# A change to a kernel

A Trainium2 kernel in raw Bass. Each change is traced through the code before it is run; then its result is given, and at the end why.

## The inputs

From the reference program:

~~~python
D_MODEL = 1024
BATCH = 1
SEQ = 256
DEPTH = 1
N_META = 16
RMS_EPS = 1e-6
N_HEADS = 16
HEAD_DIM = 64
ATTN_WIDTH = N_HEADS * HEAD_DIM
ROT_DIM = HEAD_DIM // 4
ROPE_THETA = 500000.0
IDX_HEADS = 8
IDX_DIM = 64
IDX_ROT_DIM = IDX_DIM // 4
TOPK_KEYS_MAX = 256
Q_BLOCK = 128
SSM_INNER = 2 * D_MODEL
SSM_HEAD_DIM = 64
SSM_HEADS = SSM_INNER // SSM_HEAD_DIM
SSM_GROUPS = 4
SSM_STATE = 128
CONV_WIDTH = 4
CONV_CH = SSM_INNER + 2 * SSM_GROUPS * SSM_STATE
CHUNK = 128
N_EXPERTS = 32
TOP_K = 4
EXPERT_FF = D_MODEL
SWIGLU_LIMIT = 7.0
SWIGLU_ALPHA = 1.702
N_BRANCH = 2
IN_SPLITS = (ATTN_WIDTH, ATTN_WIDTH, ATTN_WIDTH, IDX_HEADS * IDX_DIM, IDX_DIM, IDX_HEADS, SSM_INNER, SSM_INNER, SSM_GROUPS * SSM_STATE, SSM_GROUPS * SSM_STATE, SSM_HEADS, N_BRANCH * D_MODEL)
IN_WIDTH = sum(IN_SPLITS)
kernel_name = "hybrid_dsa_ssd_moe_block"
_drawn_inputs = setup_inputs
def setup_inputs(seed: int = 0) -> dict:
    key = jax.random.key(seed)
    ks = jax.random.split(key, 21)
    def nrm(k, shape, scale):
        return jax.random.normal(k, shape, jnp.float32) * scale
    dt0 = jnp.exp(jax.random.uniform(ks[6], (DEPTH, SSM_HEADS), jnp.float32) * (math.log(0.1) - math.log(0.001)) + math.log(0.001))
    return {
        'x': nrm(ks[0], (BATCH, SEQ, D_MODEL), 1.0),
        'meta_tokens': nrm(ks[1], (N_META, D_MODEL), 1.0),
        'norm1_g': 1.0 + nrm(ks[2], (DEPTH, D_MODEL), 0.05),
        'w_in': nrm(ks[3], (DEPTH, D_MODEL, IN_WIDTH), D_MODEL ** -0.5),
        'conv_w': nrm(ks[4], (DEPTH, CONV_WIDTH, CONV_CH), CONV_WIDTH ** -0.5),
        'conv_b': nrm(ks[5], (DEPTH, CONV_CH), 0.02),
        'dt_bias': dt0 + jnp.log(-jnp.expm1(-dt0)),
        'a_log': jnp.log(jax.random.uniform(ks[7], (DEPTH, SSM_HEADS), jnp.float32, 1.0, 16.0)),
        'd_skip': 1.0 + nrm(ks[8], (DEPTH, SSM_HEADS), 0.1),
        'ssm_norm_g': 1.0 + nrm(ks[9], (DEPTH, SSM_INNER), 0.05),
        'w_o_attn': nrm(ks[10], (DEPTH, ATTN_WIDTH, D_MODEL), ATTN_WIDTH ** -0.5),
        'w_o_ssm': nrm(ks[11], (DEPTH, SSM_INNER, D_MODEL), SSM_INNER ** -0.5),
        'w_out': nrm(ks[12], (DEPTH, D_MODEL, D_MODEL), D_MODEL ** -0.5),
        'norm2_g': 1.0 + nrm(ks[13], (DEPTH, D_MODEL), 0.05),
        'w_router': nrm(ks[14], (DEPTH, D_MODEL, N_EXPERTS), D_MODEL ** -0.5),
        'b_router': nrm(ks[15], (DEPTH, N_EXPERTS), 0.01),
        'w_gate_up': nrm(ks[16], (DEPTH, N_EXPERTS, D_MODEL, 2 * EXPERT_FF), D_MODEL ** -0.5),
        'b_gate_up': nrm(ks[17], (DEPTH, N_EXPERTS, 2 * EXPERT_FF), 0.02),
        'w_down': nrm(ks[18], (DEPTH, N_EXPERTS, EXPERT_FF, D_MODEL), EXPERT_FF ** -0.5),
        'b_down': nrm(ks[19], (DEPTH, N_EXPERTS, D_MODEL), 0.02),
        'final_g': 1.0 + nrm(ks[20], (D_MODEL,), 0.05),
    }
def setup_inputs(seed=0):
    import zlib
    import numpy as np
    out = dict(_drawn_inputs(seed))
    spreads = {}
    factors = {'b_gate_up': 5.693, 'b_down': 6.619}
    for name, (base, spread) in spreads.items():
        noise = np.random.default_rng([zlib.crc32(name.encode()), seed]).standard_normal(out[name].shape)
        drawn = base * np.exp(spread * noise) if base else spread * noise
        out[name] = jnp.asarray(drawn.astype(out[name].dtype))
    for name, factor in factors.items():
        out[name] = (out[name] * factor).astype(out[name].dtype)
    return out
~~~

## The kernel

This version passes the check below. Parts that the changes do not touch are left out, as marked.

~~~python
import math
import numpy as np
import concourse.bass as bass
from concourse import mybir
F32 = mybir.dt.float32
BF16 = mybir.dt.bfloat16
I32 = mybir.dt.int32
U32 = mybir.dt.uint32
ALU = mybir.AluOpType
ACT = mybir.ActivationFunctionType
AX = mybir.AxisListType
P = 128
D = 1024
SEQ = 256
N_META = 16
T_ALL = N_META + SEQ
RT = SEQ // P
KD = D // P
HEADS, HD = 16, 64
IDX_HEADS = 8
ROT = HD // 4
HALF = ROT // 2
ROPE_THETA = 500000.0
TOPK_KEYS = 64
SSM_INNER = 2 * D
SSM_HEADS = 32
GROUPS = 4
GH = SSM_HEADS // GROUPS
CONV_W = 4
CONV_TILES = (SSM_INNER + 2 * GROUPS * P) // P
EXPERTS = 32
TOP_K = 4
FF = D
LIMIT = 7.0
ALPHA = 1.702
EPS = 1e-6
SLOTS = 64
OVERFLOW_MAX = SEQ * TOP_K // SLOTS
MASKED = -3.0e38
PICKED = -3.3e38
UNROUTED = 1000.0
HELD = {27: [("gu", 0), ("gu", 1)], 28: [("gu", 0)], 29: [("gu", 0)], 30: [("gu", 0), ("dn", 3)], 31: [("gu", 0)]}
LOOPED = min(HELD)
C_Q, C_K, C_V, C_QI = 0, 1024, 2048, 3072
C_KI, C_Z, C_X, C_DT, C_GATE = 3584, 3656, 5704, 8776, 8808
BLOCKS = (["S"] + [f"X{i}" for i in range(6)] + [f"Z{i}" for i in range(4)] + ["QI", "K0", "K1", "V0", "V1", "Q0", "Q1"]
          + ["G2", "G3"] + [f"OS{i}" for i in range(4)] + ["G0", "G1", "OA0", "OA1", "WO0", "WO1"])
GATE_ORDER = (2, 3, 0, 1)
PAIRS = HEADS // 2
NB = {name: n for n, name in enumerate(BLOCKS)}
RING = 5
NORM_ORDER = (0, RT, 1)
K_ORDER = (1, 0) + tuple(range(2, KD))
SLOT = KD * 512
S_COLS = KD * 104
GU_PARTS = 2
DN_PARTS = 1
def constants():
    part = np.arange(P)[:, None]
    free = np.arange(P)[None, :]
    inv = np.exp(np.float32(-math.log(ROPE_THETA)) * np.arange(HALF, dtype=np.float32) / np.float32(HALF)).astype(np.float32)
    ang = np.arange(T_ALL, dtype=np.float32)[:, None] * inv[None, :]
    table = np.concatenate([np.cos(ang), np.sin(ang)], axis=1).astype(np.float32)
    rope = np.zeros((P, 3, ROT), np.float32)
    rope[:, 0] = table[N_META:N_META + P]
    rope[:, 1] = table[N_META + P:]
    rope[:N_META, 2] = table[:N_META]
    block = np.arange(1, 4)[:, None]
    parts = {
        "ident": (part == free),
        "tri_le": (part <= free),
        "tri_lt": (part < free),
        "ones": np.ones((P, P)),
        "slots": np.tile((SLOTS * np.arange(4)[:, None] + free % SLOTS).reshape(1, -1), (P, 1)),
        "causal": (free <= part),
        "causal_neg": np.where(free <= part, 0.0, MASKED),
        "experts": np.tile(np.arange(EXPERTS), (P, 1)),
        "row_expert": part % EXPERTS,
        "rope": rope.reshape(P, -1),
        "codes": np.tile((EXPERTS * block + np.arange(EXPERTS)[None, :]).reshape(1, -1), (P, 1)),
        "thresholds": np.tile((SLOTS * block + 0 * np.arange(EXPERTS)[None, :]).reshape(1, -1), (P, 1)),
        "turns": np.tile(np.arange(OVERFLOW_MAX), (P, 1)),
    }
    at, where = 0, {}
    for name, a in parts.items():
        where[name] = (at, at + a.shape[1])
        at += a.shape[1]
    return np.concatenate([a.astype(np.float32) for a in parts.values()], axis=1), where
def build(nc, x, meta_tokens, norm1_g, w_small, w_blocks, conv_w, conv_b, dt_bias, a_log, d_skip, ssm_norm_g,
          norm2_g, w_router, b_router, w_gate_up, b_gate_up, w_down, b_down, final_g, out):
    table, where = constants()
    const_dram = nc.inline_tensor(table, name="const_table")
    def mem(name, cols, dt=F32):
        return nc.alloc_sbuf_tensor(name, [P, cols], dt)
    const = mem("const", table.shape[1])
    def cst(name):
        return const[:, where[name][0]:where[name][1]]
    ident, tri_le, tri_lt, ones = cst("ident"), cst("tri_le"), cst("tri_lt"), cst("ones")
    slots = cst("slots").rearrange("p (b s) -> p b s", b=4)
    rope_tab = cst("rope").rearrange("p (t c) -> p t c", t=3)
    weights = mem("weights", (RING + 1) * SLOT)
    last_slot = weights[:, RING * SLOT:]
    hrow = mem("hrow", RT * D)[:, :].rearrange("p (t d) -> p t d", t=RT)
    cols1 = mem("cols1", P)
    cols2 = mem("cols2", 24)
    small_t = mem("small", 3 * 104)
    small = small_t[:, :].rearrange("p (t c) -> p t c", t=3)
    stat = mem("stat", 64)
    hnT = mem("hnT", KD * T_ALL)[:, :].rearrange("p (k t) -> p k t", k=KD)
# ... lines 110 to 114 left out
    g1_col = [cols1[:, 120 + k:121 + k] for k in range(KD)]
    ssmg_cols = cols2[:, 0:16]
    g2_cols = cols2[:, 16:24]
    def carver(region, start=0):
        at = [start]
        def carve(n):
            at[0] += n
            assert at[0] <= region.shape[1], (at[0], region.shape)
            return region[:, at[0] - n:at[0]]
        return carve
    def split(ap, a):
        return ap.rearrange("p (a b) -> p a b", a=a)
    early = ssmT.rearrange("p k t -> p (k t)")
    xn = split(early[:, 0:3 * D], 3)
    rows1 = early[:, 3 * D:3 * D + P]
    rows2 = early[:, 3 * D + P:3 * D + 2 * P]
    bias_raw = early[0:EXPERTS, 0:2 * FF]
    bias_part16 = early[0:EXPERTS, 2 * FF:3 * FF].bitcast(BF16)
    carve = carver(arena)
    xbcT = split(carve(CONV_TILES * T_ALL), CONV_TILES)
    hmeta = carve(D)
    conv_acc = split(carve(3 * T_ALL), 3)
    bc = split(carve(3 * 32), 3)
    dt_x, dt_n, dt_e, dt_l, dtv, adt, wdec = (split(carve(96), 3) for _ in range(7))
# ... lines 139 to 158 left out
    carve = carver(arena)
# ... lines 160 to 181 left out
    carve = carver(arena)
# ... lines 183 to 197 left out
    flags, seq = carve(96), carve(96)
# ... lines 199 to 228 left out
    PS = nc.alloc_psum_tensor("ps", [P, 8, 512], F32)
    def bank(i):
        return PS[:, i, :]
    def wslot(name):
        n = NB[name] % RING
        return split(weights[:, n * SLOT:n * SLOT + (S_COLS if name == "S" else SLOT)], KD)
    gu_chunk = [split(weights[:, 0:4 * SLOT], KD)[:, k, :] for k in range(KD)]
    dn_chunk = [weights[:, 4 * SLOT + D * k:4 * SLOT + D * (k + 1)] for k in range(4)] \
        + [last_slot[:, D * k:D * (k + 1)] for k in range(4)]
    def sem(name):
        return nc.alloc_semaphore(name)
    const_in, rows_in, vec_in, late_in = sem("const_in"), sem("rows_in"), sem("vec_in"), sem("late_in")
    x_in = [sem(f"x_in{t}") for t in range(RT + 1)]
    slot_in = [sem(f"slot_in{i}") for i in range(RING)]
    cols_ps, cols_ok = sem("cols_ps"), sem("cols_ok")
    sq1, rstd1, xn_ok, xnT_ps, hnT_ok = sem("sq1"), sem("rstd1"), sem("xn_ok"), sem("xnT_ps"), sem("hnT_ok")
    small_ps, small_ok = sem("small_ps"), sem("small_ok")
    zeroed = sem("zeroed")
    dt_dve, dt_act, acs_ps = sem("dt_dve"), sem("dt_act"), sem("acs_ps")
    conv_ps, conv_ok, xbc_ok = sem("conv_ps"), sem("conv_ok"), sem("xbc_ok")
    dve_chain, act_chain, pool_chain = sem("dve_chain"), sem("act_chain"), sem("pool_chain")
# ... lines 250 to 281 left out
    codes_ok, sq3, root3, rstd3, out_ok, out_in = sem("codes_ok"), sem("sq3"), sem("root3"), sem("rstd3"), sem("out_ok"), sem("out_in")
    def loaded(eng, name):
        n = NB[name]
        eng.wait_ge(slot_in[n % RING], 16 * (n // RING + 1))
    def used_up(name):
        i = int(name[-1]) if name[-1].isdigit() else 0
        return {"S": (small_ps, 1), "X": (conv_ps, 4 * i + 4), "Z": (z_ps, 2 * i + 2), "K": (kmeta_ps, 1), "V": (kmeta_ps, 1),
                "Q": (proj_ps, 2 if name == "QI" else 12 + 2 * i), "G": (gate_ps, 2 * (GATE_ORDER.index(i) if name[0] == "G" else 0) + 2), "OS": (os_ps, 2 * i + 2),
                "OA": (oa_ps, 3 + i), "WO": (wo_ps, i + 3)}[name if name == "S" else name[:-1]]
    def real(t):
        return slice(N_META + P * t, N_META + P * t + P)
    block = nc.Block()
    with block:
        @block.sync
        def _(sp):
            for t in NORM_ORDER:
                if t < RT:
                    sp.dma_start(hrow[:, t, :], x[0, P * t:P * t + P, :]).then_inc(x_in[t], 16)
                else:
                    sp.dma_start(hmeta[0:N_META, :], meta_tokens).then_inc(x_in[t], 16)
            sp.dma_start(rows1[96:120, :], conv_b[0].rearrange("(j p) -> j p", p=P)).then_inc(rows_in, 16)
            sp.dma_start(rows1[120:128, :], norm1_g[0].rearrange("(j p) -> j p", p=P)).then_inc(rows_in, 16)
            sp.dma_start(rows2[0:16, :], ssm_norm_g[0].rearrange("(j p) -> j p", p=P)).then_inc(rows_in, 16)
            sp.dma_start(rows2[16:24, :], norm2_g[0].rearrange("(j p) -> j p", p=P)).then_inc(rows_in, 16)
            for i, v in enumerate((dt_bias, a_log, d_skip)):
                sp.dma_start(bc[:, i, :], v[0].partition_broadcast(P)).then_inc(vec_in, 16)
            def load_held(keys):
                for e, kind, i in keys:
                    if kind == "gu":
                        at = FF * 2 * (i % 4)
                        sp.dma_start(held[e, kind, i][0], w_gate_up[e, i // 4, :, at:at + 2 * FF]).then_inc(held_in[e, kind, i], 16)
                    else:
                        for part, kk in zip(held[e, kind, i], (2 * i, 2 * i + 1)):
                            sp.dma_start(part, w_down[e, 0, :, D * kk:D * kk + D]).then_inc(held_in[e, kind, i], 16)
            def load_down(e, i, cols=slice(0, 2 * SLOT)):
                dst = weights[:, 4 * SLOT + cols.start:4 * SLOT + cols.stop]
                sp.dma_start(dst, w_down[bass.ds(e, 1), i, :, cols].rearrange("e p n -> (e p) n")).then_inc(dn_in[i], 16)
            def load_gate_up(e, i, cols=slice(0, 2 * SLOT)):
                dst = weights[:, 2 * SLOT * i + cols.start:2 * SLOT * i + cols.stop]
                sp.dma_start(dst, w_gate_up[bass.ds(e, 1), i, :, cols].rearrange("e p n -> (e p) n")).then_inc(gu_in[i], 16)
            lower, upper = slice(0, SLOT), slice(SLOT, 2 * SLOT)
            for n, name in enumerate(BLOCKS):
                if name == "X0":
                    sp.wait_ge(rows_in, 80)
                if name == "WO0":
                    sp.wait_ge(pv_ps, PAIRS)
                    sp.dma_start(w_r, w_router[0].rearrange("(k p) n -> p k n", p=P)).then_inc(late_in, 16)
                    sp.dma_start(br_bc, b_router[0].partition_broadcast(P)).then_inc(late_in, 16)
                    sp.dma_start(bdn[0:EXPERTS, :], b_down[0]).then_inc(late_in, 16)
                    sp.dma_start(gf_bc, final_g.partition_broadcast(P)).then_inc(late_in, 16)
                    load_down(0, 0, upper)
                    load_held(held_gu[0:3])
                if n >= RING:
                    sp.wait_ge(*used_up(BLOCKS[n - RING]))
                if name == "X4":
                    sp.wait_ge(hnT_ok, KD)
                    sp.dma_start(bias_raw, b_gate_up[0]).then_inc(bias_in, 16)
                if name == "S":
                    sp.dma_start(weights[:, 0:S_COLS], w_small).then_inc(slot_in[0], 16)
                else:
                    at = n % RING * SLOT
                    sp.dma_start(weights[:, at:at + SLOT], w_blocks[n - 1]).then_inc(slot_in[n % RING], 16)
            def load_expert(u, e, peeled=False):
                def kept_out(v, kind, kk):
                    return peeled and (("gu", kk) if kind == "gu" else ("dn", kk // 2)) in HELD.get(v, [])
                def wanted(v, kind, i, per):
                    return [kk for kk in range(per * i, per * i + per) if not kept_out(v, kind, kk)]
# ... lines 349 to 396 left out
        def _(pool):
            def per_head(v):
                return v.unsqueeze(2).broadcast_to([v.shape[0], GH, HD])
            pool.wait_ge(bias_in, 16)
            for i in range(3):
                pool.tensor_copy(bias_part16, bias_raw).then_inc(bias_part, 1)
                pool.wait_ge(bias_part, 2 * i + 1)
                pool.tensor_copy(bias_parts[EXPERTS * i:EXPERTS * i + EXPERTS, :], bias_part16)
                pool.tensor_tensor(bias_raw, bias_raw, bias_part16, ALU.subtract).then_inc(bias_part, 1)
                pool.wait_ge(bias_part, 2 * i + 2)
            pool.wait_ge(vec_in, 48)
            pool.wait_ge(dt_dve, 5)
            for g in range(GROUPS):
                hs = slice(GH * g, GH * g + GH)
                for t in range(RT):
                    pool.wait_ge(xrow_ok, 3 * g + t + 1)
                    if g:
                        pool.wait_ge(yd_ps, 2 * g)
                        pool.wait_ge(y_ok, 2 * g)
                    pool.tensor_tensor(xdt[:, t].rearrange("p (h e) -> p h e", h=GH), xr[:, t].rearrange("p (h e) -> p h e", h=GH),
                                       per_head(dtv[:, t, hs]), ALU.mult).then_inc(pool_x, 1)
                    pool.tensor_tensor(xsk[:, t].rearrange("p (h e) -> p h e", h=GH), xr[:, t].rearrange("p (h e) -> p h e", h=GH),
                                       per_head(bc[:, 2, hs]), ALU.mult).then_inc(pool_x, 1)
                    if t == 0:
                        if g:
                            pool.wait_ge(state_ps, 2 * g)
                        pool.tensor_tensor(xdec.rearrange("p (h e) -> p h e", h=GH), xr[:, t].rearrange("p (h e) -> p h e", h=GH),
                                           per_head(wdec[:, 0, hs]), ALU.mult).then_inc(pool_x, 1)
                pool.wait_ge(xrow_ok, 3 * g + 3)
                pool.tensor_tensor(xmdec[0:N_META].rearrange("p (h e) -> p h e", h=GH), xm[0:N_META].rearrange("p (h e) -> p h e", h=GH),
                                   per_head(wdec[0:N_META, 2, hs]), ALU.mult).then_inc(pool_x, 1)
        @block.tensor
        def _(pe):
            def turn(dst, src):
                return pe.transpose(dst, src, ident[0:src.shape[0], 0:src.shape[0]])
            pe.wait_ge(const_in, 16)
            pe.wait_ge(rows_in, 80)
            turn(bank(0)[:, 0:P], rows1)
            turn(bank(0)[:, P:P + 24], rows2[0:24, :]).then_inc(cols_ps, 1)
            pe.wait_ge(cols_ok, 1)
            for i, t in enumerate(NORM_ORDER):
                pe.wait_ge(xn_ok, i + 1)
                for k in K_ORDER:
                    mm = turn(bank(k)[:, real(t) if t < RT else slice(0, N_META)], xn[0:P if t < RT else N_META, t, P * k:P * k + P])
                    if i == len(NORM_ORDER) - 1:
                        mm.then_inc(xnT_ps, 1)
            def small_proj():
                loaded(pe, "S")
                for t in range(3):
                    rows = real(t) if t < 2 else slice(0, N_META)
                    m = P if t < 2 else N_META
                    for k in range(KD):
                        mm = pe.matmul(bank(0)[0:m, 104 * t:104 * t + 104], hnT[:, k, rows], wslot("S")[:, k, 0:104],
                                       start=(k == 0), stop=(k == KD - 1))
                mm.then_inc(small_ps, 1)
            for j in range(CONV_TILES):
                name = f"X{j // 4}"
                if j % 4 == 0:
                    loaded(pe, name)
                if j >= 7:
                    pe.wait_ge(conv_ok, j - 6)
                for i, k in enumerate(K_ORDER):
                    if j == 0:
                        pe.wait_ge(hnT_ok, i + 1)
                    mm = pe.matmul(bank(1 + j % 7)[:, 0:T_ALL], wslot(name)[:, k, P * (j % 4):P * (j % 4) + P], hnT[:, k, :],
                                   start=(i == 0), stop=(i == KD - 1))
                mm.then_inc(conv_ps, 1)
                if j == 0:
                    small_proj()
                if j == 9:
                    pe.wait_ge(dt_dve, 3)
                    pe.wait_ge(small_ok, 1)
                    for t in range(3):
                        n = P if t < 2 else N_META
# ... lines 471 to 573 left out
            def at(i):
                return slice(P * i, P * i + P)
# ... lines 576 to 582 left out
            def turn_keys(ks):
                for k in ks:
                    turned([(slice(0, N_META), kraw[0:N_META, 2, P * k:P * k + P]), (real(0), kraw[:, 0, P * k:P * k + P]),
                            (real(1), kraw[:, 1, P * k:P * k + P])])
            def turn_queries(k):
                turned([(at(2 * i + t), qraw[:, t, P * (k + i):P * (k + i) + P]) for i in range(2) for t in range(RT)])
# ... lines 589 to 681 left out
            def values(p):
                pe.wait_ge(pT_ok, 2 * p + 2)
                heads_of = [(o, slice(HD * (2 * p + o), HD * (2 * p + o) + HD)) for o in range(2)]
                out_ = [bank(4 + p % 2)[64 * o:64 * o + 64, :] for o in range(2)]
                for o, hc in heads_of:
                    pe.matmul(out_[o][:, 0:SEQ], vraw[:, 0, hc], probT[:, o, 0:SEQ], start=True, stop=False)
                for o, hc in heads_of:
                    pe.matmul(out_[o][:, 0:SEQ], vraw[0:N_META, 2, hc], probT[0:N_META, o, 384:640], start=False, stop=False)
                for o, hc in heads_of:
                    mm = pe.matmul(out_[o][:, P:SEQ], vraw[:, 1, hc], probT[:, o, 256:384], start=False, stop=True)
                mm.then_inc(pv_ps, 1)
# ... lines 693 to 715 left out
            def turn_u(t):
                pe.wait_ge(u_ok, 2 * t + 2)
                for k in range(KD):
                    mm = turn(bank(2 * t + k // 4)[:, at(k % 4)], gates[:, t, P * k:P * k + P])
                mm.then_inc(uT_ps, 1)
# ... lines 721 to 756 left out
            def open_sums(t):
                for c in range(2):
                    mm = pe.matmul(bank(2 * t + c), ident, hrow[:, t, 512 * c:512 * c + 512], start=True, stop=False, skip_group_check=True)
                return mm
# ... lines 761 to 843 left out
            def prepare(u):
                gather(u)
                turn_tokens(u)
                start_bias(u)
# ... lines 848 to 877 left out
        def _(act_e):
            chain = [0]
            def link(ins):
                chain[0] += 1
                ins.then_inc(act_chain, 1)
                act_e.wait_ge(act_chain, chain[0])
            def act_f(o, i, f, **kw):
                return nc.scalar.activation(o, i, f, **kw)
            def copy(o, i):
                return nc.scalar.activation(o, i, ACT.Copy)
            act_e.dma_start(const[:, :], const_dram[:, :]).then_inc(const_in, 16)
            act_e.dma_start(rows1[0:96, :], conv_w[0].rearrange("w (j p) -> (w j) p", p=P)).then_inc(rows_in, 16)
            act_e.wait_ge(zeroed, 2)
            act_f(stat[:, 9:10], stat[:, 8:9], ACT.Sqrt)
            for i, t in enumerate(NORM_ORDER):
                n = P if t < RT else N_META
                src = hrow[:, t, :] if t < RT else hmeta[0:n, :]
                act_e.wait_ge(x_in[t], 16)
                act_f(xn[0:n, t, :], src, ACT.Square, accum_out=stat[0:n, t:t + 1]).then_inc(sq1, 1)
                act_e.wait_ge(sq1, i + 1)
                act_f(stat[0:n, 3 + t:4 + t], stat[0:n, t:t + 1], ACT.Sqrt, scale=1.0 / D, bias=stat[0:n, 8:9]).then_inc(rstd1, 1)
            act_e.wait_ge(small_ps, 1)
            copy(small[:, 0:2, :].rearrange("p t c -> p (t c)"), bank(0)[:, 0:208])
            copy(small[0:N_META, 2, :], bank(0)[0:N_META, 208:312]).then_inc(small_ok, 1)
            act_e.wait_ge(dt_dve, 1)
            link(act_f(dt_e, dt_n, ACT.Exp))
            act_e.wait_ge(vec_in, 48)
            act_f(ea_log, bc[:, 1, :], ACT.Exp)
            act_f(dt_l, dt_e, ACT.Ln, bias=ones[:, 0:1]).then_inc(dt_act, 1)
            for j in range(CONV_TILES):
                act_e.wait_ge(conv_ok, j + 1)
                act_f(xbcT[:, j, :], conv_acc[:, j % 3, :], ACT.Silu, bias=convb_col[j]).then_inc(xbc_ok, 1)
                if j == 11:
                    act_e.wait_ge(acs_ps, 1)
                    copy(acs.rearrange("p a b -> p (a b)"), bank(0)[:, 0:192]).then_inc(dt_act, 1)
            act_e.wait_ge(dt_dve, 4)
            act_e.wait_ge(dt_act, 2)
            act_f(eacs, acs[:, 0:2, :], ACT.Exp)
            act_f(cdec, acs[:, 3, :], ACT.Exp)
            act_f(wdec, wdec, ACT.Exp).then_inc(dt_act, 1)
            def y_square(g, t):
                act_e.wait_ge(y_ok, 2 * g + t + 1)
# ... lines 920 to 946 left out
            def projected(n, d):
                act_e.wait_ge(proj_ps, n + 1)
                copy(d, bank(2 + n % 4)).then_inc(proj_ok, 1)
            def half(v, c, t):
                return v[:, t, 512 * c:512 * c + 512]
            def turned(m, b, d, cols):
                act_e.wait_ge(turn_ps, m + 1)
                copy(d, bank(b)[:, cols]).then_inc(turn_ok, 1)
# ... lines 955 to 959 left out
            def keys_turned(ks):
                for k in ks:
                    turned(3 + k, (6, 7, 0, 1)[k % 4], kT[:, k, :], slice(0, T_ALL))
            def queries_turned(j):
                turned(3 + KD + j, j % 2, qT[:, 2 * j:2 * j + 2, :].rearrange("p k t -> p (k t)"), slice(0, 512))
# ... lines 965 to 995 left out
            def gate_tanh(n):
                b, t = GATE_ORDER[n // 2], n % 2
                act_e.wait_ge(gate_ps, n + 1)
                act_f(gates[:, t, 512 * b:512 * b + 512], bank(6 + t), ACT.Tanh, scale=0.5).then_inc(gate_ok, 1)
# ... lines 1000 to 1011 left out
            def attn_copy(p):
                act_e.wait_ge(pv_ps, p + 1)
                copy(attnT[:, p, :], bank(4 + p % 2)[:, 0:SEQ]).then_inc(attnT_ok, 1)
# ... lines 1015 to 1037 left out
            def square(t, c):
                act_e.wait_ge(h2_ok, 2 * t + c + 1)
                act_f(junk[2 * t + c], hrow[:, t, 512 * c:512 * c + 512], ACT.Square, accum_out=rstat[:, 2 * t + c:2 * t + c + 1]).then_inc(sq2, 1)
            def rows_turned(t):
                act_e.wait_ge(hn2T_ps, t + 1)
                copy(hn2T[:, 4:8, P * t:P * t + P], split(bank(5 + 2 * t), 4)).then_inc(h2T_act, 1)
# ... lines 1044 to 1060 left out
            def tokens_out(u):
                act_e.wait_ge(xrow_ps2, u + 1)
                copy(xrow, bank(6)).then_inc(xrow_sb, 1)
# ... lines 1064 to 1088 left out
            for t in range(RT):
                act_e.wait_ge(*((scat_ps, EXPERTS + 1) if t else (scat_top_ps, EXPERTS)))
                act_f(junk2[t], PS[:, 2 * t:2 * t + 2, :], ACT.Square, accum_out=rstat[:, t:t + 1]).then_inc(sq3, 1)
                act_e.wait_ge(sq3, t + 1)
                act_f(rstat[:, 2 + t:3 + t], rstat[:, t:t + 1], ACT.Sqrt, scale=1.0 / D, bias=stat[:, 8:9]).then_inc(root3, 1)
        @block.vector
        def _(dve):
            V = nc.vector
            chain = [0]
            def link(ins):
                chain[0] += 1
                ins.then_inc(dve_chain, 1)
                dve.wait_ge(dve_chain, chain[0])
            V.memset(small_t[:, 208:312], 0.0).then_inc(zeroed, 1)
            V.memset(stat[:, 8:9], EPS).then_inc(zeroed, 1)
            for i, t in enumerate(NORM_ORDER):
                n = P if t < RT else N_META
                src = hrow[:, t, :] if t < RT else hmeta[0:n, :]
                dve.wait_ge(rstd1, i + 1)
                link(V.reciprocal(stat[0:n, 3 + t:4 + t], stat[0:n, 3 + t:4 + t]))
                V.tensor_scalar(xn[0:n, t, :], src, stat[0:n, 3 + t:4 + t], None, ALU.mult).then_inc(xn_ok, 1)
            dve.wait_ge(cols_ps, 1)
            V.tensor_copy(cols1[:, :], bank(0)[:, 0:P])
            V.tensor_copy(cols2[:, :], bank(0)[:, P:P + 24]).then_inc(cols_ok, 1)
            dve.wait_ge(cols_ok, 1)
            for i, k in enumerate(K_ORDER):
                dve.wait_ge(xnT_ps, i + 1)
                V.tensor_scalar(hnT[:, k, :], bank(k)[:, 0:T_ALL], g1_col[k], None, ALU.mult).then_inc(hnT_ok, 1)
            dve.wait_ge(small_ok, 1)
            dve.wait_ge(vec_in, 48)
            link(V.tensor_tensor(dt_x, small[:, :, 72:104], bc[:, 0, :].unsqueeze(1).broadcast_to([P, 3, 32]), ALU.add))
            V.scalar_tensor_tensor(out=dt_n, in0=dt_x, scalar=-1.0, in1=dt_x, op0=ALU.mult, op1=ALU.min).then_inc(dt_dve, 1)
            def conv(j):
                dve.wait_ge(conv_ps, j + 1)
                if j >= 3:
                    dve.wait_ge(xbc_ok, j - 2)
                ps, ca = bank(1 + j % 7), conv_acc[:, j % 3, :]
                link(V.tensor_scalar(ca, ps[:, 0:T_ALL], conv_col[3][j], None, ALU.mult))
                for back in range(1, CONV_W):
                    i = V.scalar_tensor_tensor(out=ca[:, back:], in0=ps[:, 0:T_ALL - back], scalar=conv_col[3 - back][j],
                                               in1=ca[:, back:], op0=ALU.mult, op1=ALU.add)
                    if back < CONV_W - 1:
                        link(i)
                i.then_inc(conv_ok, 1)
            for j in range(CONV_TILES):
                conv(j)
                if j == 1:
                    dve.wait_ge(dt_act, 1)
                    V.scalar_tensor_tensor(out=dtv, in0=dt_x, scalar=0.0, in1=dt_l, op0=ALU.max, op1=ALU.add).then_inc(dt_dve, 1)
                    dve.wait_ge(dt_dve, 2)
                    V.scalar_tensor_tensor(out=adt, in0=dtv, scalar=-1.0, in1=ea_log.unsqueeze(1).broadcast_to([P, 3, 32]),
                                           op0=ALU.mult, op1=ALU.mult).then_inc(dt_dve, 1)
                if j == 14:
                    dve.wait_ge(dt_act, 2)
                    V.tensor_tensor(wdec, acs[:, 3:6, :], acs[:, 0:3, :], ALU.subtract).then_inc(dt_dve, 1)
            dve.wait_ge(dt_act, 3)
            V.tensor_tensor(wdec, wdec, dtv, ALU.mult).then_inc(dt_dve, 1)
            def per_head(v):
                return v.unsqueeze(2).broadcast_to([P, GH, HD])
            def heads(v):
                return v.rearrange("p (h e) -> p h e", h=GH)
            def decay_args(g, t):
# ... lines 1151 to 1305 left out
            def gated_ssm(t, c):
                dve.wait_ge(os_ps, 4 * c + t + 3)
                g = gates[:, t, D + 512 * c:D + 512 * c + 512]
                V.scalar_tensor_tensor(out=g, in0=g, scalar=1.0, in1=bank(6 + t), op0=ALU.add, op1=ALU.mult).then_inc(os_ok, 1)
# ... lines 1310 to 1322 left out
            for t in range(RT):
                for c in range(2):
# ... lines 1325 to 1328 left out
                    dve.wait_ge(os_ok, 4)
                    V.tensor_tensor(g, g, s1, ALU.add).then_inc(u_ok, 1)
                if t == 0:
                    dve.wait_ge(uT_ps, 1)
                    V.tensor_copy(uT[:, 4:8, 0:P], split(bank(1), 4)).then_inc(uT_dve, 1)
            dve.wait_ge(uT_ps, 2)
            V.tensor_copy(uT[:, 4:8, P:SEQ], split(bank(3), 4)).then_inc(uT_dve, 1)
            def residual(t, c):
                dve.wait_ge(wo_ps, 2 * t + c + 1)
                h = hrow[:, t, 512 * c:512 * c + 512]
                V.scalar_tensor_tensor(out=h, in0=bank(2 * t + c), scalar=0.5, in1=h, op0=ALU.mult, op1=ALU.add).then_inc(h2_ok, 1)
            def rows_turned(t):
                dve.wait_ge(hn2T_ps, t + 1)
                V.tensor_copy(hn2T[:, 0:4, P * t:P * t + P], split(bank(4 + 2 * t), 4)).then_inc(h2T_dve, 1)
            dve.wait_ge(late_in, 64)
            V.tensor_tensor(w_r, w_r, g2_cols.unsqueeze(2).broadcast_to([P, KD, EXPERTS]), ALU.mult).then_inc(wr_ok, 1)
            residual(0, 0)
            residual(0, 1)
# ... lines 1347 to 1382 left out
            def slot_ids(b):
                return slots[:, 0, :] if b is None else slots[:, bass.ds(b, 1), :].rearrange("p b s -> p (b s)")
# ... lines 1385 to 1446 left out
            for t in range(RT):
                dve.wait_ge(root3, t + 1)
                V.reciprocal(rstat[:, 4 + t:5 + t], rstat[:, 2 + t:3 + t]).then_inc(rstd3, 1)
                dve.wait_ge(rstd3, t + 1)
                V.scalar_tensor_tensor(out=split(final[:, t, :], 2), in0=PS[:, 2 * t:2 * t + 2, :], scalar=rstat[:, 4 + t:5 + t],
                                       in1=split(gf_bc, 2), op0=ALU.mult, op1=ALU.mult).then_inc(out_ok, 1)
_INS = ["x", "meta_tokens", "norm1_g", "w_small", "w_blocks", "conv_w", "conv_b", "dt_bias", "a_log", "d_skip", "ssm_norm_g",
        "norm2_g", "w_router", "b_router", "w_gate_up", "b_gate_up", "w_down", "b_down", "final_g"]
def laid_out(inputs):
    w_in = np.asarray(inputs["w_in"])[0].reshape(KD, P, -1)
    o_ssm, o_attn, w_out = (np.asarray(inputs[n])[0] for n in ("w_o_ssm", "w_o_attn", "w_out"))
    def block(name):
        i = int(name[-1]) if name[-1].isdigit() else 0
        if name[:2] == "OS":
            return o_ssm[D * (i % 2):D * (i % 2) + D].reshape(KD, P, -1)[:, :, 512 * (i // 2):512 * (i // 2) + 512]
        if name[:2] in ("OA", "WO"):
            return (o_attn if name[:2] == "OA" else w_out).reshape(KD, P, -1)[:, :, 512 * i:512 * i + 512]
        base = {"X": C_X, "Z": C_Z, "K": C_K, "V": C_V, "Q": C_Q, "G": C_GATE}[name[0]]
        at = C_QI if name == "QI" else base + 512 * i
        return w_in[:, :, at:at + 512]
    def rows(a):
        return a.transpose(1, 0, 2).reshape(P, -1)
    gate_up = np.asarray(inputs["w_gate_up"])[0].reshape(EXPERTS, GU_PARTS, KD // GU_PARTS, P, 2 * FF)
    down = np.asarray(inputs["w_down"])[0].reshape(EXPERTS, DN_PARTS, KD // DN_PARTS, P, D)
    return {
        **inputs,
        "w_small": rows(np.concatenate([w_in[:, :, C_KI:C_KI + 72], w_in[:, :, C_DT:C_DT + 32]], axis=2)),
        "w_blocks": np.stack([rows(block(name)) for name in BLOCKS[1:]]),
        "w_gate_up": gate_up.transpose(0, 1, 3, 2, 4).reshape(EXPERTS, GU_PARTS, P, 2 * SLOT),
        "w_down": down.transpose(0, 1, 3, 2, 4).reshape(EXPERTS, DN_PARTS, P, 2 * SLOT),
    }
def kernel(**inputs):
# ... lines 1479 to 1484 left out
    for name in _INS:
        a = _np.ascontiguousarray(laid[name])
        arrays[f"in_{name}_dram"] = a
        args.append(nc.dram_tensor(f"in_{name}_dram", a.shape, _mybir.dt.from_np(a.dtype), kind="ExternalInput").ap())
    args.append(nc.dram_tensor("out_dram", (1, SEQ, D), _mybir.dt.float32, kind="ExternalOutput").ap())
# ... lines 1490 to 1493 left out
~~~

## The check

Each version is built for the chip and then run in the instruction-level simulator with its race detector on. The run must end, and the outputs must be finite and agree with the reference within bounds. A version can fail by a data race, a semaphore race, a deadlock, NaN or inf, wrong values, a read of memory that it has not written, or a refusal by the build. The simulator fills memory that was never written with NaN and refuses most reads of bytes that still belong to an earlier tile.

## Change 1, to the kernel above

~~~diff
--- before.py
+++ after.py
@@ -49,8 +49,7 @@
 PAIRS = HEADS // 2
 NB = {name: n for n, name in enumerate(BLOCKS)}
 RING = 5
-NORM_ORDER = (0, RT, 1)
-K_ORDER = (1, 0) + tuple(range(2, KD))
+RAW = 2
 SLOT = KD * 512
 S_COLS = KD * 104
 GU_PARTS = 2
@@ -70,7 +69,6 @@
         "ident": (part == free),
         "tri_le": (part <= free),
         "tri_lt": (part < free),
-        "ones": np.ones((P, P)),
         "slots": np.tile((SLOTS * np.arange(4)[:, None] + free % SLOTS).reshape(1, -1), (P, 1)),
         "causal": (free <= part),
         "causal_neg": np.where(free <= part, 0.0, MASKED),
@@ -86,8 +84,7 @@
         where[name] = (at, at + a.shape[1])
         at += a.shape[1]
     return np.concatenate([a.astype(np.float32) for a in parts.values()], axis=1), where
-def build(nc, x, meta_tokens, norm1_g, w_small, w_blocks, conv_w, conv_b, dt_bias, a_log, d_skip, ssm_norm_g,
-          norm2_g, w_router, b_router, w_gate_up, b_gate_up, w_down, b_down, final_g, out):
+def build(nc, x, x_t, cols_in, heads_in, w_small, w_blocks, w_router, b_router, w_gate_up, b_gate_up, w_down, b_down, final_g, out):
     table, where = constants()
     const_dram = nc.inline_tensor(table, name="const_table")
     def mem(name, cols, dt=F32):
@@ -95,14 +92,14 @@
     const = mem("const", table.shape[1])
     def cst(name):
         return const[:, where[name][0]:where[name][1]]
-    ident, tri_le, tri_lt, ones = cst("ident"), cst("tri_le"), cst("tri_lt"), cst("ones")
+    ident, tri_le, tri_lt, ones = cst("ident"), cst("tri_le"), cst("tri_lt"), mem("ones", P)[:, :]
     slots = cst("slots").rearrange("p (b s) -> p b s", b=4)
     rope_tab = cst("rope").rearrange("p (t c) -> p t c", t=3)
     weights = mem("weights", (RING + 1) * SLOT)
     last_slot = weights[:, RING * SLOT:]
     hrow = mem("hrow", RT * D)[:, :].rearrange("p (t d) -> p t d", t=RT)
-    cols1 = mem("cols1", P)
-    cols2 = mem("cols2", 24)
+    cols = mem("cols", P + 24)
+    cols1, cols2 = cols[:, 0:P], cols[:, P:P + 24]
     small_t = mem("small", 3 * 104)
     small = small_t[:, :].rearrange("p (t c) -> p t c", t=3)
     stat = mem("stat", 64)
@@ -125,14 +122,16 @@
     def split(ap, a):
         return ap.rearrange("p (a b) -> p a b", a=a)
     early = ssmT.rearrange("p k t -> p (k t)")
-    xn = split(early[:, 0:3 * D], 3)
-    rows1 = early[:, 3 * D:3 * D + P]
-    rows2 = early[:, 3 * D + P:3 * D + 2 * P]
+    xT = split(early[:, 0:KD * T_ALL], KD)
+    early_rest = early[:, KD * T_ALL:]
+    xg = split(last_slot[:, 0:KD * T_ALL], KD)
+    start_rest = last_slot[:, KD * T_ALL:]
+    squares = [early_rest[:, 0:4 * T_ALL], start_rest[:, 0:4 * T_ALL]]
+    rstd_row, unscaled = start_rest[:, 4 * T_ALL:5 * T_ALL], split(start_rest[:, 5 * T_ALL:7 * T_ALL], RAW)
     bias_raw = early[0:EXPERTS, 0:2 * FF]
     bias_part16 = early[0:EXPERTS, 2 * FF:3 * FF].bitcast(BF16)
     carve = carver(arena)
     xbcT = split(carve(CONV_TILES * T_ALL), CONV_TILES)
-    hmeta = carve(D)
     conv_acc = split(carve(3 * T_ALL), 3)
     bc = split(carve(3 * 32), 3)
     dt_x, dt_n, dt_e, dt_l, dtv, adt, wdec = (split(carve(96), 3) for _ in range(7))
@@ -232,16 +231,21 @@
     def wslot(name):
         n = NB[name] % RING
         return split(weights[:, n * SLOT:n * SLOT + (S_COLS if name == "S" else SLOT)], KD)
+    def conv_weights(j, k):
+        if j < 4:
+            return weights[:, SLOT:2 * SLOT].rearrange("p (h k c) -> p h k c", h=2, k=KD)[:, j // 2, k, P * (j % 2):P * (j % 2) + P]
+        return wslot(f"X{j // 4}")[:, k, P * (j % 4):P * (j % 4) + P]
     gu_chunk = [split(weights[:, 0:4 * SLOT], KD)[:, k, :] for k in range(KD)]
     dn_chunk = [weights[:, 4 * SLOT + D * k:4 * SLOT + D * (k + 1)] for k in range(4)] \
         + [last_slot[:, D * k:D * (k + 1)] for k in range(4)]
     def sem(name):
         return nc.alloc_semaphore(name)
     const_in, rows_in, vec_in, late_in = sem("const_in"), sem("rows_in"), sem("vec_in"), sem("late_in")
-    x_in = [sem(f"x_in{t}") for t in range(RT + 1)]
+    x_in = [sem(f"x_in{i}") for i in range(2)]
+    hrow_in, x0_in = sem("hrow_in"), sem("x0_in")
     slot_in = [sem(f"slot_in{i}") for i in range(RING)]
-    cols_ps, cols_ok = sem("cols_ps"), sem("cols_ok")
-    sq1, rstd1, xn_ok, xnT_ps, hnT_ok = sem("sq1"), sem("rstd1"), sem("xn_ok"), sem("xnT_ps"), sem("hnT_ok")
+    xg_ok, sq1, sums_ok, sums_ps, root1, rstd1, hnT_ok = (sem(n) for n in (
+        "xg_ok", "sq1", "sums_ok", "sums_ps", "root1", "rstd1", "hnT_ok"))
     small_ps, small_ok = sem("small_ps"), sem("small_ok")
     zeroed = sem("zeroed")
     dt_dve, dt_act, acs_ps = sem("dt_dve"), sem("dt_act"), sem("acs_ps")
@@ -294,17 +298,9 @@
     with block:
         @block.sync
         def _(sp):
-            for t in NORM_ORDER:
-                if t < RT:
-                    sp.dma_start(hrow[:, t, :], x[0, P * t:P * t + P, :]).then_inc(x_in[t], 16)
-                else:
-                    sp.dma_start(hmeta[0:N_META, :], meta_tokens).then_inc(x_in[t], 16)
-            sp.dma_start(rows1[96:120, :], conv_b[0].rearrange("(j p) -> j p", p=P)).then_inc(rows_in, 16)
-            sp.dma_start(rows1[120:128, :], norm1_g[0].rearrange("(j p) -> j p", p=P)).then_inc(rows_in, 16)
-            sp.dma_start(rows2[0:16, :], ssm_norm_g[0].rearrange("(j p) -> j p", p=P)).then_inc(rows_in, 16)
-            sp.dma_start(rows2[16:24, :], norm2_g[0].rearrange("(j p) -> j p", p=P)).then_inc(rows_in, 16)
-            for i, v in enumerate((dt_bias, a_log, d_skip)):
-                sp.dma_start(bc[:, i, :], v[0].partition_broadcast(P)).then_inc(vec_in, 16)
+            sp.dma_start(xT[:, 0:4, :], x_t[0].rearrange("p (k t) -> p k t", k=4)).then_inc(x_in[0], 16)
+            sp.dma_start(cols[:, :], cols_in).then_inc(rows_in, 16)
+            sp.dma_start(xT[:, 4:8, :], x_t[1].rearrange("p (k t) -> p k t", k=4)).then_inc(x_in[1], 16)
             def load_held(keys):
                 for e, kind, i in keys:
                     if kind == "gu":
@@ -321,8 +317,6 @@
                 sp.dma_start(dst, w_gate_up[bass.ds(e, 1), i, :, cols].rearrange("e p n -> (e p) n")).then_inc(gu_in[i], 16)
             lower, upper = slice(0, SLOT), slice(SLOT, 2 * SLOT)
             for n, name in enumerate(BLOCKS):
-                if name == "X0":
-                    sp.wait_ge(rows_in, 80)
                 if name == "WO0":
                     sp.wait_ge(pv_ps, PAIRS)
                     sp.dma_start(w_r, w_router[0].rearrange("(k p) n -> p k n", p=P)).then_inc(late_in, 16)
@@ -336,8 +330,15 @@
                 if name == "X4":
                     sp.wait_ge(hnT_ok, KD)
                     sp.dma_start(bias_raw, b_gate_up[0]).then_inc(bias_in, 16)
+                if name == "Z0":
+                    sp.dma_start(hrow, x[0].rearrange("(t p) d -> p t d", p=P)).then_inc(hrow_in, 16)
                 if name == "S":
+                    sp.dma_start(weights[:, SLOT:SLOT + SLOT // 2], w_blocks[0, :, 0:SLOT // 2]).then_inc(x0_in, 16)
+                    sp.dma_start(const[:, :], const_dram[:, :]).then_inc(const_in, 16)
                     sp.dma_start(weights[:, 0:S_COLS], w_small).then_inc(slot_in[0], 16)
+                    sp.dma_start(bc.rearrange("p i h -> p (i h)"), heads_in).then_inc(vec_in, 16)
+                elif name == "X0":
+                    sp.dma_start(weights[:, SLOT + SLOT // 2:2 * SLOT], w_blocks[0, :, SLOT // 2:]).then_inc(slot_in[1], 16)
                 else:
                     at = n % RING * SLOT
                     sp.dma_start(weights[:, at:at + SLOT], w_blocks[n - 1]).then_inc(slot_in[n % RING], 16)
@@ -404,7 +405,7 @@
                 pool.tensor_copy(bias_parts[EXPERTS * i:EXPERTS * i + EXPERTS, :], bias_part16)
                 pool.tensor_tensor(bias_raw, bias_raw, bias_part16, ALU.subtract).then_inc(bias_part, 1)
                 pool.wait_ge(bias_part, 2 * i + 2)
-            pool.wait_ge(vec_in, 48)
+            pool.wait_ge(vec_in, 16)
             pool.wait_ge(dt_dve, 5)
             for g in range(GROUPS):
                 hs = slice(GH * g, GH * g + GH)
@@ -429,17 +430,6 @@
         def _(pe):
             def turn(dst, src):
                 return pe.transpose(dst, src, ident[0:src.shape[0], 0:src.shape[0]])
-            pe.wait_ge(const_in, 16)
-            pe.wait_ge(rows_in, 80)
-            turn(bank(0)[:, 0:P], rows1)
-            turn(bank(0)[:, P:P + 24], rows2[0:24, :]).then_inc(cols_ps, 1)
-            pe.wait_ge(cols_ok, 1)
-            for i, t in enumerate(NORM_ORDER):
-                pe.wait_ge(xn_ok, i + 1)
-                for k in K_ORDER:
-                    mm = turn(bank(k)[:, real(t) if t < RT else slice(0, N_META)], xn[0:P if t < RT else N_META, t, P * k:P * k + P])
-                    if i == len(NORM_ORDER) - 1:
-                        mm.then_inc(xnT_ps, 1)
             def small_proj():
                 loaded(pe, "S")
                 for t in range(3):
@@ -450,20 +440,27 @@
                                        start=(k == 0), stop=(k == KD - 1))
                 mm.then_inc(small_ps, 1)
             for j in range(CONV_TILES):
-                name = f"X{j // 4}"
-                if j % 4 == 0:
-                    loaded(pe, name)
+                if j == 0:
+                    pe.wait_ge(x0_in, 16)
+                elif j == 2 or j % 4 == 0:
+                    loaded(pe, f"X{j // 4}")
                 if j >= 7:
                     pe.wait_ge(conv_ok, j - 6)
-                for i, k in enumerate(K_ORDER):
+                for k in range(KD):
                     if j == 0:
-                        pe.wait_ge(hnT_ok, i + 1)
-                    mm = pe.matmul(bank(1 + j % 7)[:, 0:T_ALL], wslot(name)[:, k, P * (j % 4):P * (j % 4) + P], hnT[:, k, :],
-                                   start=(i == 0), stop=(i == KD - 1))
+                        pe.wait_ge(xg_ok, k + 1)
+                    elif j == RAW:
+                        pe.wait_ge(hnT_ok, k + 1)
+                    mm = pe.matmul(bank(1 + j % 7)[:, 0:T_ALL], conv_weights(j, k), (xg if j < RAW else hnT)[:, k, :],
+                                   start=(k == 0), stop=(k == KD - 1))
                 mm.then_inc(conv_ps, 1)
                 if j == 0:
+                    pe.wait_ge(sums_ok, 4)
+                    pe.matmul(bank(0)[:, 0:T_ALL], ones, squares[0][:, 0:T_ALL], start=True, stop=True).then_inc(sums_ps, 1)
+                if j == RAW:
                     small_proj()
                 if j == 9:
+                    pe.wait_ge(const_in, 16)
                     pe.wait_ge(dt_dve, 3)
                     pe.wait_ge(small_ok, 1)
                     for t in range(3):
@@ -885,23 +882,19 @@
                 return nc.scalar.activation(o, i, f, **kw)
             def copy(o, i):
                 return nc.scalar.activation(o, i, ACT.Copy)
-            act_e.dma_start(const[:, :], const_dram[:, :]).then_inc(const_in, 16)
-            act_e.dma_start(rows1[0:96, :], conv_w[0].rearrange("w (j p) -> (w j) p", p=P)).then_inc(rows_in, 16)
-            act_e.wait_ge(zeroed, 2)
+            act_e.wait_ge(zeroed, 3)
             act_f(stat[:, 9:10], stat[:, 8:9], ACT.Sqrt)
-            for i, t in enumerate(NORM_ORDER):
-                n = P if t < RT else N_META
-                src = hrow[:, t, :] if t < RT else hmeta[0:n, :]
-                act_e.wait_ge(x_in[t], 16)
-                act_f(xn[0:n, t, :], src, ACT.Square, accum_out=stat[0:n, t:t + 1]).then_inc(sq1, 1)
-                act_e.wait_ge(sq1, i + 1)
-                act_f(stat[0:n, 3 + t:4 + t], stat[0:n, t:t + 1], ACT.Sqrt, scale=1.0 / D, bias=stat[0:n, 8:9]).then_inc(rstd1, 1)
+            for i in range(2):
+                act_e.wait_ge(x_in[i], 16)
+                act_f(squares[i], xT[:, 4 * i:4 * i + 4, :].rearrange("p k t -> p (k t)"), ACT.Square).then_inc(sq1, 1)
+            act_e.wait_ge(sums_ps, 1)
+            act_f(rstd_row, bank(0)[:, 0:T_ALL], ACT.Sqrt, scale=1.0 / D, bias=stat[:, 8:9]).then_inc(root1, 1)
             act_e.wait_ge(small_ps, 1)
             copy(small[:, 0:2, :].rearrange("p t c -> p (t c)"), bank(0)[:, 0:208])
             copy(small[0:N_META, 2, :], bank(0)[0:N_META, 208:312]).then_inc(small_ok, 1)
             act_e.wait_ge(dt_dve, 1)
             link(act_f(dt_e, dt_n, ACT.Exp))
-            act_e.wait_ge(vec_in, 48)
+            act_e.wait_ge(vec_in, 16)
             act_f(ea_log, bc[:, 1, :], ACT.Exp)
             act_f(dt_l, dt_e, ACT.Ln, bias=ones[:, 0:1]).then_inc(dt_act, 1)
             for j in range(CONV_TILES):
@@ -1101,28 +1094,32 @@
                 dve.wait_ge(dve_chain, chain[0])
             V.memset(small_t[:, 208:312], 0.0).then_inc(zeroed, 1)
             V.memset(stat[:, 8:9], EPS).then_inc(zeroed, 1)
-            for i, t in enumerate(NORM_ORDER):
-                n = P if t < RT else N_META
-                src = hrow[:, t, :] if t < RT else hmeta[0:n, :]
-                dve.wait_ge(rstd1, i + 1)
-                link(V.reciprocal(stat[0:n, 3 + t:4 + t], stat[0:n, 3 + t:4 + t]))
-                V.tensor_scalar(xn[0:n, t, :], src, stat[0:n, 3 + t:4 + t], None, ALU.mult).then_inc(xn_ok, 1)
-            dve.wait_ge(cols_ps, 1)
-            V.tensor_copy(cols1[:, :], bank(0)[:, 0:P])
-            V.tensor_copy(cols2[:, :], bank(0)[:, P:P + 24]).then_inc(cols_ok, 1)
-            dve.wait_ge(cols_ok, 1)
-            for i, k in enumerate(K_ORDER):
-                dve.wait_ge(xnT_ps, i + 1)
-                V.tensor_scalar(hnT[:, k, :], bank(k)[:, 0:T_ALL], g1_col[k], None, ALU.mult).then_inc(hnT_ok, 1)
-            dve.wait_ge(small_ok, 1)
-            dve.wait_ge(vec_in, 48)
-            link(V.tensor_tensor(dt_x, small[:, :, 72:104], bc[:, 0, :].unsqueeze(1).broadcast_to([P, 3, 32]), ALU.add))
-            V.scalar_tensor_tensor(out=dt_n, in0=dt_x, scalar=-1.0, in1=dt_x, op0=ALU.mult, op1=ALU.min).then_inc(dt_dve, 1)
+            V.memset(ones, 1.0).then_inc(zeroed, 1)
+            dve.wait_ge(rows_in, 16)
+            for i in range(2):
+                dve.wait_ge(x_in[i], 16)
+                for k in range(4 * i, 4 * i + 4):
+                    V.tensor_scalar(xg[:, k, :], xT[:, k, :], g1_col[k], None, ALU.mult).then_inc(xg_ok, 1)
+            dve.wait_ge(sq1, 2)
+            for n in (4, 2, 1):
+                other = squares[1][:, 0:4 * T_ALL] if n == 4 else squares[0][:, n * T_ALL:2 * n * T_ALL]
+                V.tensor_tensor(squares[0][:, 0:n * T_ALL], squares[0][:, 0:n * T_ALL], other, ALU.add).then_inc(sums_ok, 2 if n == 1 else 1)
+                if n > 1:
+                    dve.wait_ge(sums_ok, 1 if n == 4 else 2)
+            dve.wait_ge(root1, 1)
+            V.reciprocal(rstd_row, rstd_row).then_inc(rstd1, 1)
+            dve.wait_ge(rstd1, 1)
+            dve.wait_ge(xg_ok, KD)
+            for k in range(KD):
+                V.tensor_tensor(hnT[:, k, :], xg[:, k, :], rstd_row, ALU.mult).then_inc(hnT_ok, 1)
             def conv(j):
                 dve.wait_ge(conv_ps, j + 1)
                 if j >= 3:
                     dve.wait_ge(xbc_ok, j - 2)
                 ps, ca = bank(1 + j % 7), conv_acc[:, j % 3, :]
+                if j < RAW:
+                    link(V.tensor_tensor(unscaled[:, j, :], ps[:, 0:T_ALL], rstd_row, ALU.mult))
+                    ps = unscaled[:, j, :]
                 link(V.tensor_scalar(ca, ps[:, 0:T_ALL], conv_col[3][j], None, ALU.mult))
                 for back in range(1, CONV_W):
                     i = V.scalar_tensor_tensor(out=ca[:, back:], in0=ps[:, 0:T_ALL - back], scalar=conv_col[3 - back][j],
@@ -1131,8 +1128,13 @@
                         link(i)
                 i.then_inc(conv_ok, 1)
             for j in range(CONV_TILES):
+                if j == RAW:
+                    dve.wait_ge(small_ok, 1)
+                    dve.wait_ge(vec_in, 16)
+                    link(V.tensor_tensor(dt_x, small[:, :, 72:104], bc[:, 0, :].unsqueeze(1).broadcast_to([P, 3, 32]), ALU.add))
+                    V.scalar_tensor_tensor(out=dt_n, in0=dt_x, scalar=-1.0, in1=dt_x, op0=ALU.mult, op1=ALU.min).then_inc(dt_dve, 1)
                 conv(j)
-                if j == 1:
+                if j == RAW + 1:
                     dve.wait_ge(dt_act, 1)
                     V.scalar_tensor_tensor(out=dtv, in0=dt_x, scalar=0.0, in1=dt_l, op0=ALU.max, op1=ALU.add).then_inc(dt_dve, 1)
                     dve.wait_ge(dt_dve, 2)
@@ -1334,6 +1336,7 @@
             dve.wait_ge(uT_ps, 2)
             V.tensor_copy(uT[:, 4:8, P:SEQ], split(bank(3), 4)).then_inc(uT_dve, 1)
             def residual(t, c):
+                dve.wait_ge(hrow_in, 16)
                 dve.wait_ge(wo_ps, 2 * t + c + 1)
                 h = hrow[:, t, 512 * c:512 * c + 512]
                 V.scalar_tensor_tensor(out=h, in0=bank(2 * t + c), scalar=0.5, in1=h, op0=ALU.mult, op1=ALU.add).then_inc(h2_ok, 1)
@@ -1450,8 +1453,7 @@
                 dve.wait_ge(rstd3, t + 1)
                 V.scalar_tensor_tensor(out=split(final[:, t, :], 2), in0=PS[:, 2 * t:2 * t + 2, :], scalar=rstat[:, 4 + t:5 + t],
                                        in1=split(gf_bc, 2), op0=ALU.mult, op1=ALU.mult).then_inc(out_ok, 1)
-_INS = ["x", "meta_tokens", "norm1_g", "w_small", "w_blocks", "conv_w", "conv_b", "dt_bias", "a_log", "d_skip", "ssm_norm_g",
-        "norm2_g", "w_router", "b_router", "w_gate_up", "b_gate_up", "w_down", "b_down", "final_g"]
+_INS = ["x", "x_t", "cols_in", "heads_in", "w_small", "w_blocks", "w_router", "b_router", "w_gate_up", "b_gate_up", "w_down", "b_down", "final_g"]
 def laid_out(inputs):
     w_in = np.asarray(inputs["w_in"])[0].reshape(KD, P, -1)
     o_ssm, o_attn, w_out = (np.asarray(inputs[n])[0] for n in ("w_o_ssm", "w_o_attn", "w_out"))
@@ -1468,10 +1470,18 @@
         return a.transpose(1, 0, 2).reshape(P, -1)
     gate_up = np.asarray(inputs["w_gate_up"])[0].reshape(EXPERTS, GU_PARTS, KD // GU_PARTS, P, 2 * FF)
     down = np.asarray(inputs["w_down"])[0].reshape(EXPERTS, DN_PARTS, KD // DN_PARTS, P, D)
+    seq = np.concatenate([np.asarray(inputs["meta_tokens"]), np.asarray(inputs["x"])[0]], axis=0)
+    columns = [np.asarray(inputs[n])[0].reshape(-1, P).T for n in ("conv_w", "conv_b", "norm1_g", "ssm_norm_g", "norm2_g")]
+    heads = np.concatenate([np.asarray(inputs[n])[0] for n in ("dt_bias", "a_log", "d_skip")])
+    blocks = [rows(block(name)) for name in BLOCKS[1:]]
+    blocks[0] = blocks[0].reshape(P, KD, 2, 256).transpose(0, 2, 1, 3).reshape(P, SLOT)
     return {
         **inputs,
+        "x_t": seq.T.reshape(2, 4, P, T_ALL).transpose(0, 2, 1, 3).reshape(2, P, 4 * T_ALL),
+        "cols_in": np.concatenate(columns, axis=1),
+        "heads_in": np.broadcast_to(heads, (P, 96)),
         "w_small": rows(np.concatenate([w_in[:, :, C_KI:C_KI + 72], w_in[:, :, C_DT:C_DT + 32]], axis=2)),
-        "w_blocks": np.stack([rows(block(name)) for name in BLOCKS[1:]]),
+        "w_blocks": np.stack(blocks),
         "w_gate_up": gate_up.transpose(0, 1, 3, 2, 4).reshape(EXPERTS, GU_PARTS, P, 2 * SLOT),
         "w_down": down.transpose(0, 1, 3, 2, 4).reshape(EXPERTS, DN_PARTS, P, 2 * SLOT),
     }
~~~

### Trace

1. The diff, hunk by hunk.
 - Constants: `NORM_ORDER` and `K_ORDER` go, `RAW = 2` comes; "ones" leaves the table.
 - `build` arguments: `x_t`, `cols_in`, `heads_in` replace the norm, conv and head vectors.
 - Buffers: `ones` becomes its own tile; `cols` (152 columns) replaces `cols1` and `cols2`; `xT` and `squares[0]` lie in `early`; `xg`, `squares[1]`, `rstd_row`, `unscaled` lie in `last_slot`; `hmeta` leaves the arena.
 - `conv_weights` is added for the halved X0 block.
 - Semaphores: `x_in` has two entries; `hrow_in`, `x0_in`, `xg_ok`, `sums_ok`, `sums_ps`, `root1` are new.
 - Sync: new loads, X0 in two halves, const after the first half, `hrow` at Z0.
 - Pool: `vec_in` wait 48 becomes 16.
 - Tensor: start transposes go; conv j = 0, 1 use `xg`; sum matmul into bank 0; `small_proj` after j = 2; `const_in` wait at j = 9.
 - Scalar: squares of `xT`, square root from bank 0.
 - Vector: `xg`, fold, reciprocal, `hnT`, scaling of conv 0 and 1; dt steps move to j = 2 and 3; `residual` waits for `hrow_in`.
 - Host: `x_t`, `cols_in`, `heads_in`, rearranged `blocks[0]`.

2. Sizes. `last_slot` is KD*512 = 4096 columns. `xg` takes 8*272 = 2176, leaving 1920. `squares[1]` takes 0..1088 of the rest, `rstd_row` 1088..1360, `unscaled` 1360..1904. All fit. In `early`, `xT` is 0..2176 and `squares[0]` 2176..3264; the old `rows2` ended at 3328, so the region reaches at least that far. `ones` adds 128 columns and the table loses 128; `cols` equals the two old tiles.

3. Host layouts. `seq.T` is [1024, 272], reshaped (2,4,128,272) and transposed to (2,128,4,272), so `x_t[i]` holds k = 4i..4i+3 on the right partitions, meta tokens in columns 0..15 as `real(t)` expects. `columns` gives 96 + 24 + 8 + 16 + 8 = 152, so norm1 sits at 120..127 as in `g1_col`. `heads` is 3*32 = 96, matching `bc`. `_INS` has the order of the `build` arguments. The new `blocks[0]` is (half, k, 256): for j = 3, `conv_weights` takes h = 1, k, columns 128..255, the original columns 384..511. Agreement holds.

4. X0 loading. The first half goes to `weights[:, SLOT:SLOT + SLOT // 2]` with `x0_in`; the second increments `slot_in[1]` to 16. PE waits `x0_in` 16 at j = 0, and at j == 2 `loaded(pe, "X0")` asks for 16. j = 0, 1 read only half 0. Could X5 (n = 6, slot 1) overwrite too early? It waits `conv_ps` 4, raised after j = 3. Its increments reach 32, and `loaded` at j = 20 asks 32; no two loads on that semaphore are in flight together.

5. Vector start. `dve.wait_ge(rows_in, 16)` covers `g1_col`, and `x_in[i]` covers `xT`. `xg_ok` reaches 8, one per k, and PE waits k + 1 in j = 0. The scalar engine waits `zeroed` 3 (three memsets), then squares each half and raises `sq1` to 2.

6. The fold. n = 4 adds `squares[1]` and makes `sums_ok` 1, waited for; n = 2 adds columns 544..1088 into 0..544, making 2, waited for; n = 1 adds 272..544 into 0..272 with an increment of 2, making 4. PE's `pe.wait_ge(sums_ok, 4)` can be met only after the last add. Is `then_inc(sums_ok, 2 if n == 1 else 1)` legal? The Trainium skill's overview gives compute semaphores a step of 1, in a short list of constraints. The printed code has no other compute step of two. This leaves a small build risk; the arithmetic itself is exact, and a single engine makes all these increments.

7. Sum matmul. `ones` is written by the vector engine before `zeroed` 3; scalar waits for that, raises `sq1`, vector waits `sq1`, then raises `sums_ok`: so PE's read is ordered. Ones [128,128] times [128,272] puts the total on all partitions, 272 of 512 fp32 columns of bank 0. Scalar reads bank 0 after `sums_ps`, writes `rstd_row`, raises `root1`; vector inverts it behind `root1` and writes `hnT` behind `rstd1`. `EPS` comes from `stat[:, 8:9]`, written before `zeroed`.

8. Bank 0 reuse. `small_proj` at j = 2 writes bank 0 after PE waited `hnT_ok` 8. That follows `rstd1`, which follows `root1`, hence the scalar read. `small_proj` reads `hnT` complete for the same reason. At j = 9 `small_ok` 1 precedes the next group in bank 0. The PSUM page's same-bank collision rule is met by these waits.

9. Conv 0 and 1. `ps` times `rstd_row` equals the product with scaled inputs, since the scale is per token column. The instruction has one PSUM and one SBUF input, within the PSUM page's limit of one PSUM tensor. `link` orders the write of `unscaled[:, j]` before its reads. Bank 1 is rewritten at j = 7 after `conv_ok` 1; j = 8 waits `conv_ok` 2.

10. Deadlock question over the moved dt steps. PE: j = 0, sum, j = 1, j = 2 after `hnT_ok` 8, `small_proj`. Vector: conv 0, conv 1, then `small_ok`, which scalar raises after `small_ps`. Vector raises `dt_dve` 1, runs conv 2; scalar computes Exp and Ln and raises `dt_act` 1, then Silu 0 on `conv_ok` 1. Conv 3 waits `xbc_ok` 1, already reachable. After it `dt_act` 1 allows `dt_dve` 2 and 3. PE's j = 9 needs `conv_ok` 3 and `dt_dve` 3. Scalar at j = 11 waits `acs_ps`, PE's work at j = 9. Vector at j = 14 waits `dt_act` 2, produced after `conv_ok` 12. The last trip, j = 23, has the old waits. No cycle appears.

11. Removed waits. The old PE wait on `const_in` covered everyone. Printed uses before j = 9 need no table: `ones` is memset and no transpose remains. Later vector work is behind `dt_act` 3, behind scalar's `acs_ps` wait, behind PE's `const_in`. `vec_in` now counts one DMA; all three printed waits say 16.

12. Reuse of `early` and `last_slot`. `bias_raw` overlaps `xT`; its DMA waits `hnT_ok` 8, after `sq1` 2 and every `xg` write, so both readers of `xT` are finished. `bias_part16` overlaps `squares[0]`; Pool waits `bias_in`, and the last PE read precedes `root1`, hence `hnT_ok`. `load_down(0, 0, upper)` writes `last_slot` after `pv_ps` 8, well past conv 1.

13. `hrow`. One DMA at Z0 writes both halves; shapes are [128, 2, 1024] on both sides. Printed consumers are `residual`, now behind `hrow_in` 16, then `square` behind `h2_ok` and `open_sums`. No printed write precedes it.

14. Arena shift. Removing `hmeta` moves `conv_acc`, `bc` and the dt tiles down 1024 columns, so later carvings overlap different buffers. Those carvings and some of their users are left out; no conflict can be shown from the printed lines.

15. Weighing. The riskiest new access is `xT` under the bias DMA, closed by `sp.wait_ge(hnT_ok, KD)`. The residual doubts are the unseen arena aliases and the increment of two. No printed line fails, so the forecast is a pass.

Verdict before the run: it passes the check (chance of passing: 79 in 100).

### Result

The version passed the check. It also gave the right result on a Trainium2 chip.

## Why change 1 passed

A near version failed with a data race:

~~~text
RaceCondition: Single-core race (core 0)
WRITE(weights) without proper synchronization with prior op READ(weights) which is DVE instruction #28, but this WRITE is only synchronized with DVE instructions through #27.
[cut]
~~~

From that version to this one:

~~~diff
--- before.py
+++ after.py
@@ -128,5 +128,5 @@
     start_rest = last_slot[:, KD * T_ALL:]
     squares = [early_rest[:, 0:4 * T_ALL], start_rest[:, 0:4 * T_ALL]]
-    rstd_row, unscaled = start_rest[:, 4 * T_ALL:5 * T_ALL], start_rest[:, 5 * T_ALL:6 * T_ALL]
+    rstd_row, unscaled = start_rest[:, 4 * T_ALL:5 * T_ALL], split(start_rest[:, 5 * T_ALL:7 * T_ALL], RAW)
     bias_raw = early[0:EXPERTS, 0:2 * FF]
     bias_part16 = early[0:EXPERTS, 2 * FF:3 * FF].bitcast(BF16)
@@ -1119,6 +1119,6 @@
                 ps, ca = bank(1 + j % 7), conv_acc[:, j % 3, :]
                 if j < RAW:
-                    link(V.tensor_tensor(unscaled, ps[:, 0:T_ALL], rstd_row, ALU.mult))
-                    ps = unscaled
+                    link(V.tensor_tensor(unscaled[:, j, :], ps[:, 0:T_ALL], rstd_row, ALU.mult))
+                    ps = unscaled[:, j, :]
                 link(V.tensor_scalar(ca, ps[:, 0:T_ALL], conv_col[3][j], None, ALU.mult))
                 for back in range(1, CONV_W):
~~~

The easiest place to break was the scratch row of conv 0 and conv 1. In `conv(j)` every vector instruction passes through `link` except the last, `back = 3`, which only does `i.then_inc(conv_ok, 1)`. Before its first write, `conv(1)` waits only for `conv_ps`; the `xbc_ok` wait starts at `j >= 3`. So nothing orders that write after conv 0's last read of the scratch.

The code needs no such order: `split(start_rest[:, 5 * T_ALL:7 * T_ALL], RAW)` gives each j its own 272 columns, and `unscaled[:, j, :]` is both written and read.

The near version had one `unscaled` row. Counting its vector instructions from 1, waits excluded: three memsets, eight `xg`, three adds, the reciprocal, eight `hnT` make 23; conv 0 takes 24 to 28. #28 is then the unlinked `back = 3` read, and #27 is the `back = 2` link. The WRITE is likely conv 1's `tensor_tensor` into the shared row, which lies in `weights` through `last_slot`. The message omits the writer's number.

The rule comes from the message: a same-engine overwrite needs synchronization with the earlier read. The VectorE page measures read-after-write without a semaphore, not this overwrite. Whether the near version goes wrong on a chip: not run.

The trace in hindsight. The forecast was right. The deciding place is step 9, and it is incomplete: "`link` orders the write of `unscaled[:, j]` before its reads" covers one trip, but never asks whether conv 1's write overtakes conv 0's unlinked last read. Step 2's range 1360..1904, 544 columns or two rows of 272, holds the answer without drawing it. Step 15 ranked other accesses as riskiest.

The pass settles the open doubt of step 6: an increment of 2 was accepted by the build, and the chip run gave the right result. Step 14 rested on left-out carvings; the checker reported no conflict there, and the chip result was right.

To carry over. When a loop gains a scratch buffer on one engine, compare its next trip's first write with the previous trip's last read: if that read carries no wait, give each trip its own slice or order the two.
